# A change to a kernel

A Trainium2 kernel in Tile. Each change is traced through the code before it is run; then its result is given, and at the end why.

## The inputs

From the reference program:

~~~python
D_MODEL = 2048
BATCH = 1
SEQ = 256
DEPTH = 1
DIFF_WIDTH = D_MODEL // 2
SB_WIDTH = D_MODEL - DIFF_WIDTH
DIFF_QK_DIM = 64
DIFF_V_DIM = 2 * DIFF_QK_DIM
DIFF_HEADS = DIFF_WIDTH // DIFF_V_DIM
SB_HEAD_DIM = 128
SB_HEADS = SB_WIDTH // SB_HEAD_DIM
D_FF = 4 * D_MODEL
ROPE_THETA = 500000.0
ROPE_FRACTION_DEN = 4
BLOCK_Q = 128
NORM_EPS = 1e-6
NEG_INF = -1e30
PROJ_SPLITS = (
    2 * DIFF_HEADS * DIFF_QK_DIM,
    2 * DIFF_HEADS * DIFF_QK_DIM,
    DIFF_HEADS * DIFF_V_DIM,
    SB_HEADS * SB_HEAD_DIM,
    SB_HEADS * SB_HEAD_DIM,
    SB_HEADS * SB_HEAD_DIM,
)
PROJ_WIDTH = sum(PROJ_SPLITS)
kernel_name = "hymba_diff_stickbreaking_hybrid"
_first_inputs = setup_inputs
_narrow_inputs = setup_inputs
_drawn_inputs = setup_inputs
def setup_inputs(seed: int = 0) -> dict:
    key = jax.random.key(seed)
    ks = jax.random.split(key, 16)
    f32 = jnp.float32
    def normal(k, shape, scale):
        return jax.random.normal(k, shape, f32) * scale
    return {
        "x": normal(ks[0], (BATCH, SEQ, D_MODEL), 1.0),
        "ln1": 1.0 + normal(ks[1], (DEPTH, D_MODEL), 0.02),
        "w_in": normal(ks[2], (DEPTH, D_MODEL, PROJ_WIDTH), D_MODEL ** -0.5),
        "lambda_q1": normal(ks[3], (DEPTH, DIFF_QK_DIM), 0.1),
        "lambda_k1": normal(ks[4], (DEPTH, DIFF_QK_DIM), 0.1),
        "lambda_q2": normal(ks[5], (DEPTH, DIFF_QK_DIM), 0.1),
        "lambda_k2": normal(ks[6], (DEPTH, DIFF_QK_DIM), 0.1),
        "diff_head_norm": 1.0 + normal(ks[7], (DEPTH, DIFF_V_DIM), 0.02),
        "sb_head_norm": 1.0 + normal(ks[8], (DEPTH, SB_HEAD_DIM), 0.02),
        "w_out": normal(ks[9], (DEPTH, DIFF_WIDTH + SB_WIDTH, D_MODEL), (DIFF_WIDTH + SB_WIDTH) ** -0.5),
        "ln2": 1.0 + normal(ks[10], (DEPTH, D_MODEL), 0.02),
        "w_mlp_in": normal(ks[11], (DEPTH, D_MODEL, D_FF), D_MODEL ** -0.5),
        "w_mlp_out": normal(ks[12], (DEPTH, D_FF, D_MODEL), 0.2 * D_FF ** -0.5),
        "ln_f": 1.0 + normal(ks[13], (D_MODEL,), 0.02),
    }
def setup_inputs(seed=0):
    import zlib
    import numpy as np
    out = dict(_first_inputs(seed))
    spreads = {}
    factors = {'ln1': 2.785,
     'lambda_q1': 4.798,
     'lambda_k1': 3.482,
     'lambda_q2': 8.0,
     'diff_head_norm': 6.236,
     'sb_head_norm': 5.155,
     'ln2': 8.0,
     'ln_f': 2.775}
    for name, (base, spread) in spreads.items():
        noise = np.random.default_rng([zlib.crc32(name.encode()), seed]).standard_normal(out[name].shape)
        drawn = base * np.exp(spread * noise) if base else spread * noise
        out[name] = jnp.asarray(drawn.astype(out[name].dtype))
    for name, factor in factors.items():
        out[name] = (out[name] * factor).astype(out[name].dtype)
    return out
def setup_inputs(seed=0):
    out = dict(_narrow_inputs(seed))
    wider = {'lambda_q2': 12.0, 'diff_head_norm': 3.85, 'sb_head_norm': 3.8, 'ln_f': 3.12}
    for name, times in wider.items():
        mean = out[name].mean()
        out[name] = (mean + times * (out[name] - mean)).astype(out[name].dtype)
    return out
def setup_inputs(seed=0):
    import zlib
    import numpy as np
    out = dict(_drawn_inputs(seed))
    spreads = {}
    factors = {'lambda_q2': 6.33}
    for name, (base, spread) in spreads.items():
        noise = np.random.default_rng([zlib.crc32(name.encode()), seed]).standard_normal(out[name].shape)
        drawn = base * np.exp(spread * noise) if base else spread * noise
        out[name] = jnp.asarray(drawn.astype(out[name].dtype))
    for name, factor in factors.items():
        out[name] = (out[name] * factor).astype(out[name].dtype)
    return out
~~~

## The kernel

This version passes the check below.

~~~python
import math
from collections import deque
from contextlib import ExitStack
import concourse.bass as bass
import concourse.tile as tile
from concourse import mybir
from concourse.masks import make_identity
from concourse._compat import with_exitstack
F32 = mybir.dt.float32
F32R = mybir.dt.float32r
BF16 = mybir.dt.bfloat16
AF = mybir.ActivationFunctionType
ALU = mybir.AluOpType
AX = mybir.AxisListType
PSUM = bass.MemoryType.PSUM
P = 128
S = 256
D = 2048
DFF = 4 * D
NT = S // P
KT = D // P
NB = 512
CK = 4
HK = 2
HG = 4
EPS = 1e-6
TINY = 1e-36
NEG = -1e30
BIG = 2.0 ** 95
FMAX = 3.4028235e38
LN_IN = 2.0 ** -32
LN_OUT = -16.0 * math.log(2.0)
LAM_INIT = 0.8 - 0.6 * math.exp(-0.3 * 0)
W_BUFS = 3
S_BUFS = 4
AHEAD = 3
@with_exitstack
def tile_hybrid_layer(
    ctx: ExitStack,
    tc: tile.TileContext,
    x: bass.AP,
    ln1: bass.AP,
    w_in: bass.AP,
    lambda_q1: bass.AP,
    lambda_k1: bass.AP,
    lambda_q2: bass.AP,
    lambda_k2: bass.AP,
    diff_head_norm: bass.AP,
    sb_head_norm: bass.AP,
    w_out: bass.AP,
    ln2: bass.AP,
    w_mlp_in: bass.AP,
    w_mlp_out: bass.AP,
    ln_f: bass.AP,
    rope: bass.AP,
    out: bass.AP,
):
    nc = tc.nc
    nc.scalar.preload_act_table_set("natural_log_exp_and_others")
    cpool = ctx.enter_context(tc.tile_pool(name="cpool", bufs=1))
    wpool = ctx.enter_context(tc.tile_pool(name="wpool", bufs=W_BUFS))
    spool = ctx.enter_context(tc.tile_pool(name="spool", bufs=S_BUFS))
    apool = ctx.enter_context(tc.tile_pool(name="apool", bufs=16))
    tiny = ctx.enter_context(tc.tile_pool(name="tiny", bufs=4))
    x_v = x[0].rearrange("(t p) c -> p t c", p=P)
    xt = [cpool.tile([P, NT, NB], F32, tag=f"x{nb}", name=f"x{nb}") for nb in range(4)]
    rows1 = cpool.tile([KT, P], F32, name="rows1")
    rows2 = cpool.tile([KT + 2, P], F32, name="rows2")
    lamv = cpool.tile([P, 4, 64], F32, name="lamv")
    rope_t = cpool.tile([P, NT, 2, 16], F32, name="rope_t")
    def small_loads():
        nc.sync.dma_start(rows2[0:KT, :], ln2[0].rearrange("(k p) -> k p", p=P))
        nc.sync.dma_start(rows2[KT:KT + 1, :], diff_head_norm)
        nc.sync.dma_start(rows2[KT + 1:KT + 2, :], sb_head_norm)
        nc.sync.dma_start(rope_t, rope)
        for i, l in enumerate((lambda_q1, lambda_k1, lambda_q2, lambda_k2)):
            nc.sync.dma_start(lamv[:, i, :], l[0].partition_broadcast(P))
    ident = cpool.tile([P, P], F32, name="ident")
    make_identity(nc, ident)
    one_c = cpool.tile([P, 1], F32, name="one_c")
    nc.vector.memset(one_c, 1.0)
    eps_c = cpool.tile([P, 1], F32, name="eps_c")
    nc.vector.memset(eps_c, EPS * LN_IN)
    lnout_c = cpool.tile([P, 1], F32, name="lnout_c")
    nc.vector.memset(lnout_c, LN_OUT)
    three_c = cpool.tile([P, 1], F32, name="three_c")
    nc.vector.memset(three_c, 3.0)
    identb = cpool.tile([P, P], BF16, name="identb")
    nc.gpsimd.tensor_copy(identb, ident)
    negtri = cpool.tile([P, P], F32, name="negtri")
    nc.gpsimd.memset(negtri, -1.0)
    nc.gpsimd.affine_select(out=negtri, in_=negtri, compare_op=ALU.is_ge, fill=0.0,
                            base=0, pattern=[[-1, P]], channel_multiplier=1)
    negone = cpool.tile([P, P], F32, name="negone")
    nc.gpsimd.memset(negone, -1.0)
    dmask = cpool.tile([P, 2 * P], BF16, name="dmask")
    smask = cpool.tile([P, 2 * P], BF16, name="smask")
    nc.gpsimd.memset(dmask, 0.0)
    nc.gpsimd.memset(smask, 0.0)
    for seg in (0, 1):
        sl = dmask[:, seg * P:(seg + 1) * P]
        nc.gpsimd.affine_select(out=sl, in_=sl, compare_op=ALU.is_ge, fill=NEG,
                                base=0, pattern=[[-1, P]], channel_multiplier=1)
        sl = smask[:, seg * P:(seg + 1) * P]
        nc.gpsimd.affine_select(out=sl, in_=sl, compare_op=ALU.is_ge, fill=NEG,
                                base=-1, pattern=[[1, P]], channel_multiplier=-1)
    negtri_r = cpool.tile([P, P], F32R, name="negtri_r")
    nc.vector.tensor_copy(negtri_r, negtri)
    def rsqrt_mean(ss, n, width, name, r, eps=EPS, most=FMAX):
        v = tiny.tile([P, n], F32, tag=f"v{n}", name=f"v_{name}")
        nc.vector.tensor_scalar(v, ss, 1.0 / width, eps, op0=ALU.mult, op1=ALU.add)
        nc.vector.tensor_scalar(v, v, TINY, BIG, op0=ALU.max, op1=ALU.min)
        lv = tiny.tile([P, n], F32, tag=f"lv{n}", name=f"lv_{name}")
        nc.scalar.activation(lv, v, AF.Ln, scale=LN_IN)
        r0 = tiny.tile([P, n], F32, tag=f"r0{n}", name=f"r0_{name}")
        nc.scalar.activation(r0, lv, AF.Exp, scale=-0.5, bias=lnout_c)
        a = tiny.tile([P, n], F32, tag=f"a{n}", name=f"a_{name}")
        nc.vector.scalar_tensor_tensor(a, v, -0.5, r0, op0=ALU.mult, op1=ALU.mult)
        nc.vector.tensor_tensor(a, a, r0, op=ALU.mult)
        nc.vector.scalar_tensor_tensor(a, a, 1.5, r0, op0=ALU.add, op1=ALU.mult)
        nc.vector.scalar_tensor_tensor(r, ss, most, a, op0=ALU.is_le, op1=ALU.mult)
    def split_pair(dst, ps, g, per_kt):
        if per_kt:
            for j in range(HK):
                pj = ps[:, j * S:(j + 1) * S]
                nc.scalar.activation(dst[:, j, 0, :], pj, AF.Copy, scale=g[:, j:j + 1])
                nc.vector.scalar_tensor_tensor(dst[:, j, 1, :], pj, g[:, j:j + 1],
                                               dst[:, j, 0, :].bitcast(F32),
                                               op0=ALU.mult, op1=ALU.subtract)
        else:
            pv = ps.rearrange("p (k s) -> p k s", k=HK)
            nc.scalar.activation(dst[:, :, 0, :], pv, AF.Copy, scale=g)
            nc.vector.scalar_tensor_tensor(dst[:, :, 1, :], pv, g,
                                           dst[:, :, 0, :].bitcast(F32),
                                           op0=ALU.mult, op1=ALU.subtract)
    jobs = []
    chunks = []
    def add_chunk(view, products, after=None, pools=None):
        c = len(chunks)
        chunks.append(view)
        nh = CK // HK
        for h in range(nh):
            jobs.append((c, h, products, after if h == nh - 1 else None, pools))
    wt = {}
    sp = {}
    mlp = {"n": 0}
    state = {"dma": 0, "conv": 0, "job": 0, "ahead": AHEAD}
    def issue_dma():
        c = state["dma"]
        if c < len(chunks):
            pool = mlp["w"] if "w" in mlp and c % 2 else wpool
            t = pool.tile([P, CK, NB], F32, tag="w", name=f"w{c}")
            if c == 0:
                for h in range(2):
                    cs = slice(h * S, (h + 1) * S)
                    nc.sync.dma_start(xt[0][:, :, cs], x_v[:, :, cs])
                    if h == 0:
                        nc.sync.dma_start(rows1, ln1[0].rearrange("(k p) -> k p", p=P))
                    nc.sync.dma_start(t[:, h * HK:(h + 1) * HK, :], chunks[0][:, h * HK:(h + 1) * HK, :])
            else:
                if c < len(xt):
                    nc.sync.dma_start(xt[c], x_v[:, :, c * NB:(c + 1) * NB])
                nc.sync.dma_start(t, chunks[c])
            if c == 1:
                small_loads()
            wt[c] = t
            state["dma"] += 1
    def issue_conv():
        i = state["conv"]
        if i >= len(jobs):
            return
        c, h, _, _, pools = jobs[i]
        state["conv"] += 1
        if c is None:
            return
        w = wt[c][:, h * HK:(h + 1) * HK, :]
        pool = mlp["split"] if "split" in mlp and i % 3 == 2 else spool
        ph, pl = pools or ((pool, "wh"), (pool, "wl"))
        wh = ph[0].tile([P, HK, NB], F32R, tag=ph[1], name=f"wh{i}")
        for j in (range(HK) if i == 0 else (slice(0, HK),)):
            state["wh"] = nc.scalar.copy(wh[:, j], w[:, j])
        wl = pl[0].tile([P, HK, NB], F32R, tag=pl[1], name=f"wl{i}")
        for j in (range(HK) if i == 0 else (slice(0, HK),)):
            state["wl"] = nc.vector.tensor_tensor(wl[:, j], w[:, j], wh[:, j].bitcast(F32), op=ALU.subtract)
        sp[i] = (wh, wl)
        if h == CK // HK - 1:
            del wt[c]
            issue_dma()
    side = deque()
    hooks = {}
    def tick(n=2):
        for task in list(side)[:n]:
            try:
                next(task)
            except StopIteration:
                side.remove(task)
    def run_jobs(upto, nside=2):
        while state["job"] < upto:
            i = state["job"]
            if i in hooks:
                hooks[i]()
            while state["conv"] < min(i + 1 + (state["ahead"] if i >= 6 else 1), len(jobs)):
                issue_conv()
            c, h, products, after, _ = jobs[i]
            products(h, *sp.pop(i, (None, None)))
            if after is not None:
                after()
            tick(nside)
            state["job"] += 1
    def products_acc(get_acc, act, k0, first, last):
        def f(h, wh, wl):
            acc = get_acc()
            for j in range(HK):
                kt = k0 + h * HK + j
                a = act(kt)
                for t in range(NT):
                    st = slice(t * P, (t + 1) * P)
                    s0 = first and h == 0 and j == 0
                    s1 = last and h == CK // HK - 1 and j == HK - 1
                    nc.tensor.matmul(acc[t], a[:, 0, st], wh[:, j, :], start=s0, stop=False)
                    nc.tensor.matmul(acc[t], a[:, 0, st], wl[:, j, :], start=False, stop=False)
                    state["mm"] = nc.tensor.matmul(acc[t], a[:, 1, st], wh[:, j, :], start=False, stop=s1)
        return f
    def products_T(get_acc, act, k0, done):
        def f(h, wh, wl):
            acc = get_acc()
            for i in range(NB // P):
                fs = slice(i * P, (i + 1) * P)
                for j in range(HK):
                    kt = k0 + h * HK + j
                    a = act(kt)
                    nc.tensor.matmul(acc[i], wh[:, j, fs], a.rearrange("p a s -> p (a s)"),
                                     start=kt == 0, stop=False, skip_group_check=True)
                    state["mm"] = nc.tensor.matmul(acc[i][:, S:2 * S], wl[:, j, fs], a[:, 0, :],
                                                   start=False, stop=kt == KT - 1, skip_group_check=True)
                if kt == KT - 1:
                    done(i)
        return f
    xs = [None] * (KT // HK)
    mixT = [None] * (KT // HK)
    def act_xs(kt):
        return xs[kt // HK][:, kt % HK]
    def act_mix(kt):
        return mixT[kt // HK][:, kt % HK]
    ps_acc = ctx.enter_context(tc.tile_pool(name="ps_acc", bufs=4, space=PSUM))
    ps_tp = ctx.enter_context(tc.tile_pool(name="ps_tp", bufs=1, space=PSUM))
    attn = ExitStack()
    ap_ = attn.enter_context(tc.tile_pool(name="attn", bufs=2))
    ps_sc = attn.enter_context(tc.tile_pool(name="ps_sc", bufs=1, space=PSUM))
    ps_o = attn.enter_context(tc.tile_pool(name="ps_o", bufs=1, space=PSUM))
    def norm_columns(rows, n, name):
        gps = ps_sc.tile([P, n], F32, tag="sc", name=f"ps_{name}")
        nc.tensor.transpose(gps, rows, ident[:n, :n])
        g = cpool.tile([P, n], F32, name=name)
        nc.vector.tensor_copy(g, gps)
        return g
    gT = {}
    ghd = cpool.tile([P, 1], F32, name="ghd")
    lamc = cpool.tile([P, 2], F32, name="lamc")
    epsc = cpool.tile([P, 1], F32, name="epsc")
    mostc = cpool.tile([P, 1], F32, name="mostc")
    ss1 = cpool.tile([P, NT, 4], F32, name="ss1")
    rstd1 = cpool.tile([P, NT], F32, name="rstd1")
    rstd_dq = cpool.tile([P, NT], F32, name="rstd_dq")
    rstd_row = {k: cpool.tile([P, S], F32, name=f"rstd_row_{k}") for k in ("sq", "sk")}
    def sumsq(dst, src, name):
        junk = cpool.tile([P, NB], F32, tag="junk", name=f"junk_{name}")
        nc.scalar.activation(junk, src, AF.Square, accum_out=dst)
    def x_columns(nb):
        def f():
            if nb == 0:
                gT[1] = norm_columns(rows1, KT, "g1T")
            for p2 in (2 * nb, 2 * nb + 1):
                pool, tag = ((ps_tp, "tp"), (ps_o, "o"))[p2 % 2]
                tp = pool.tile([P, HK * S], F32, tag=tag, name=f"xtp{p2}")
                for j in range(HK):
                    kt = p2 * HK + j
                    for t in range(NT):
                        nc.tensor.transpose(tp[:, j * S + t * P:j * S + (t + 1) * P],
                                            xt[nb][:, t, (kt % 4) * P:(kt % 4 + 1) * P], ident)
                xs[p2] = apool.tile([P, HK, 2, S], F32R, tag="act", name=f"xs{p2}")
                split_pair(xs[p2], tp, gT[1][:, p2 * HK:(p2 + 1) * HK], True)
        return f
    for nb in range(4):
        hooks[max(0, 2 * nb - 1)] = x_columns(nb)
    def x_norm():
        for nb in range(4):
            for t in range(NT):
                sumsq(ss1[:, t, nb:nb + 1], xt[nb][:, t, :], f"x{nb}{t}")
        ss1t = tiny.tile([P, NT], F32, tag="sst", name="ss1t")
        nc.vector.tensor_reduce(ss1t, ss1, axis=AX.X, op=ALU.add)
        rsqrt_mean(ss1t, NT, D, "rstd1", rstd1)
        nc.vector.tensor_scalar_mul(rstd_dq, rstd1, 64.0 ** -0.5)
        dg = ap_.tile([P, NT, P], F32, tag="on", name="rstd_diag", bufs=1)
        for t in range(NT):
            nc.vector.tensor_scalar_mul(dg[:, t, :], ident, rstd1[:, t:t + 1])
        rp = ps_sc.tile([P, S], F32, tag="sc", name="rstd_row_ps")
        nc.tensor.matmul(rp, negone, dg.rearrange("p t s -> p (t s)"), start=True, stop=True)
        nc.vector.tensor_scalar_mul(rstd_row["sk"], rp, -1.0)
        nc.vector.tensor_scalar_mul(rstd_row["sq"], rp, -(128.0 ** -0.5))
    def parameters():
        g = norm_columns(rows2, KT + 2, "g2T")
        gT[2] = g
        nc.vector.tensor_scalar_mul(ghd, g[:, KT:KT + 1], 1.0 - LAM_INIT)
        lamp = cpool.tile([P, 2, 64], F32, name="lamp")
        nc.vector.tensor_tensor(lamp, lamv[:, 0::2, :], lamv[:, 1::2, :], op=ALU.mult)
        lams = cpool.tile([P, 2], F32, name="lams")
        nc.vector.tensor_reduce(lams, lamp, axis=AX.X, op=ALU.add)
        lame = cpool.tile([P, 2], F32, name="lame")
        nc.scalar.activation(lame, lams, AF.Exp)
        neglam = cpool.tile([P, 1], F32, name="neglam")
        nc.vector.scalar_tensor_tensor(neglam, lame[:, 1:2], -LAM_INIT, lame[:, 0:1],
                                       op0=ALU.add, op1=ALU.subtract)
        size = cpool.tile([P, 1], F32, name="lamsize")
        nc.vector.scalar_tensor_tensor(size, neglam, -1.0, neglam, op0=ALU.mult, op1=ALU.max)
        nc.vector.tensor_scalar_max(size, size, 1.0)
        c = lamc[:, 0:1]
        nc.vector.reciprocal(c, size)
        nc.vector.tensor_tensor(lamc[:, 1:2], neglam, c, op=ALU.mult)
        nc.vector.scalar_tensor_tensor(epsc, c, EPS, c, op0=ALU.mult, op1=ALU.mult)
        nc.vector.scalar_tensor_tensor(mostc, c, FMAX, c, op0=ALU.mult, op1=ALU.mult)
    def x_norm_parameters():
        with ExitStack() as st:
            st.enter_context(tc.issue_after(state["wh"].ins))
            st.enter_context(tc.issue_after(state["wl"].ins))
            st.enter_context(tc.issue_after(state["mm"].ins))
            x_norm()
            parameters()
    hooks[6] = x_norm_parameters
    grp = {}
    def prep_task(kind):
        src = grp[kind, "src"]
        v = src.rearrange("p t (g c) -> p t g c", c=64)
        cs = rope_t[:, :, 0:1, :]
        sn = rope_t[:, :, 1:2, :]
        ro = ap_.tile([P, NT, 8, 16], F32, tag="ro", name=f"ro_{kind}", bufs=1)
        rs = ap_.tile([P, NT, 8, 16], F32, tag="rs", name=f"rs_{kind}", bufs=1)
        for t in range(NT):
            nc.vector.tensor_tensor(ro[:, t, :, 0:8], v[:, t, :, 8:16],
                                    sn[:, t, :, 0:8].broadcast_to([P, 8, 8]), op=ALU.mult)
            nc.vector.tensor_tensor(ro[:, t, :, 8:16], v[:, t, :, 0:8],
                                    sn[:, t, :, 8:16].broadcast_to([P, 8, 8]), op=ALU.mult)
            nc.vector.tensor_tensor(rs[:, t], v[:, t, :, 0:16],
                                    cs[:, t].broadcast_to([P, 8, 16]), op=ALU.mult)
            nc.vector.tensor_tensor(v[:, t, :, 0:16], ro[:, t], rs[:, t], op=ALU.add)
        yield
        dst = ap_.tile([P, HG, S], F32, tag="qkT", name=f"T_{kind}", bufs=4)
        for hp in range(HG // 2):
            tp = ps_tp.tile([P, 2 * S], F32, tag="tp", name=f"tp_{kind}_{hp}")
            for hh in range(2):
                h = hp * 2 + hh
                for t in range(NT):
                    nc.tensor.transpose(tp[:, hh * S + t * P:hh * S + (t + 1) * P],
                                        src[:, t, h * P:(h + 1) * P], ident)
            yield
            nc.vector.tensor_copy(dst[:, hp * 2:hp * 2 + 2, :],
                                  tp.rearrange("p (h s) -> p h s", h=2))
        grp[kind] = dst
    def finish_pair(o, g, kt2, name, **norm):
        ov = o.rearrange("p (g c) -> p g c", c=P)
        sq = ap_.tile([P, 4, P], F32, tag="sq", name=f"sq_{name}", bufs=1)
        nc.scalar.activation(sq, ov, AF.Square)
        ss = tiny.tile([P, 4], F32, tag="hss", name=f"hss_{name}")
        nc.vector.tensor_reduce(ss, sq, axis=AX.X, op=ALU.add)
        r = tiny.tile([P, 4], F32, tag="hr", name=f"hr_{name}")
        rsqrt_mean(ss, 4, P, name, r, **norm)
        on = ap_.tile([P, 4, P], F32, tag="on", name=f"on_{name}", bufs=1)
        nc.vector.tensor_tensor(on, ov, r.unsqueeze(2).broadcast_to([P, 4, P]), op=ALU.mult)
        yield
        tp = ps_tp.tile([P, 2 * S], F32, tag="tp", name=f"mtp_{name}")
        for i in range(4):
            nc.tensor.transpose(tp[:, i * P:(i + 1) * P], on[:, i, :], ident)
        yield
        mixT[kt2] = apool.tile([P, HK, 2, S], F32R, tag="act", name=f"mixT{kt2}")
        split_pair(mixT[kt2], tp, g, False)
    def diff_task(gi):
        while f"dk{gi}" not in grp:
            yield
        qT, kT, v = grp[f"dq{gi}"], grp[f"dk{gi}"], grp[f"dv{gi}", "src"]
        for h in range(HG):
            nm = f"d{gi}{h}"
            sc = ps_sc.tile([P, 2, 512], F32, tag="sc", name=f"sc_{nm}")
            for m in range(2):
                dm = slice(m * 64, (m + 1) * 64)
                nc.tensor.matmul(sc[:, m, P:3 * P], identb, dmask, start=True, stop=False,
                                 skip_group_check=True)
                nc.tensor.matmul(sc[:, m, 0:S], qT[dm, h, P:S], kT[dm, h, 0:S],
                                 start=False, stop=False, skip_group_check=True)
                nc.tensor.matmul(sc[:, m, S:S + P], qT[dm, h, 0:P], kT[dm, h, 0:P],
                                 start=False, stop=True, skip_group_check=True)
            yield
            nm4 = tiny.tile([P, 2, 2], F32, tag="nmax", name=f"nmax_{nm}")
            nc.vector.tensor_reduce(nm4[:, 1, :], sc[:, :, 0:S], axis=AX.X, op=ALU.max, negate=True)
            nc.vector.tensor_reduce(nm4[:, 0, :], sc[:, :, S:S + P], axis=AX.X, op=ALU.max, negate=True)
            e = ap_.tile([P, 2, 3 * P], F32, tag="e", name=f"e_{nm}", bufs=3)
            es = tiny.tile([P, 2, 2], F32, tag="es", name=f"es_{nm}")
            segs = {1: slice(0, S), 0: slice(S, S + P)}
            for qt in (1, 0):
                for m in range(2):
                    nc.scalar.activation(e[:, m, segs[qt]], sc[:, m, segs[qt]], AF.Exp,
                                         bias=nm4[:, qt, m:m + 1],
                                         accum_out=es[:, qt, m:m + 1])
            er = tiny.tile([P, 2, 2], F32, tag="er", name=f"er_{nm}")
            nc.vector.reciprocal(er, es)
            nc.vector.tensor_tensor(er, er, lamc.unsqueeze(1).broadcast_to([P, 2, 2]), op=ALU.mult)
            w = e[:, 0, :]
            for qt in (1, 0):
                s = segs[qt]
                nc.vector.tensor_scalar_mul(e[:, 1, s], e[:, 1, s], er[:, qt, 1:2])
                nc.vector.scalar_tensor_tensor(w[:, s], w[:, s], er[:, qt, 0:1], e[:, 1, s],
                                               op0=ALU.mult, op1=ALU.add)
            yield
            tp = ps_tp.tile([P, 2 * S], F32, tag="tp", name=f"wtp_{nm}")
            for i in range(3):
                nc.tensor.transpose(tp[:, i * P:(i + 1) * P], w[:, i * P:(i + 1) * P], ident)
            wT = ap_.tile([P, 3 * P], F32, tag="wT", name=f"wT_{nm}")
            nc.scalar.copy(wT, tp[:, :3 * P])
            yield
            if h % 2 == 0:
                o = ps_o.tile([P, 512], F32, tag="o", name=f"o_{nm}")
            pv_products(o, h, [wT[:, S:S + P]], [wT[:, 0:P], wT[:, P:S]], v)
            if h % 2 == 1:
                yield
                yield from finish_pair(o, ghd, (gi * HG + h) // 2, nm, eps=epsc, most=mostc)
    def pv_products(o, h, lhs0, lhs1, v):
        for qt, lhs in ((0, lhs0), (1, lhs1)):
            c0 = ((h % 2) * 2 + qt) * P
            for kb, l in enumerate(lhs):
                nc.tensor.matmul(o[:, c0:c0 + P], l, v[:, kb, h * P:(h + 1) * P],
                                 start=kb == 0, stop=kb == len(lhs) - 1)
    def sb_task(gi):
        while f"sk{gi}" not in grp:
            yield
        qT, kT = grp[f"sq{gi}"], grp[f"sk{gi}"]
        for hp in range(HG // 2):
            nm = f"s{gi}{hp}"
            sc = ps_sc.tile([P, 2, 512], F32, tag="sc", name=f"sc_{nm}")
            for hh in range(2):
                h = hp * 2 + hh
                nc.tensor.matmul(sc[:, hh, P:3 * P], identb, smask, start=True, stop=False,
                                 skip_group_check=True)
                for i, (kb, qt) in enumerate(((0, 1), (0, 0), (1, 1))):
                    nc.tensor.matmul(sc[:, hh, i * P:(i + 1) * P], kT[:, h, kb * P:(kb + 1) * P],
                                     qT[:, h, qt * P:(qt + 1) * P],
                                     start=False, stop=False, skip_group_check=True)
            yield
            z = sc[:, :, :3 * P]
            t = ap_.tile([P, 2, 3 * P], F32, tag="e", name=f"t_{nm}", bufs=3)
            nc.scalar.activation(t, z, AF.Abs)
            nc.scalar.activation(t, t, AF.Exp, scale=-1.0)
            nc.scalar.activation(t, t, AF.Ln, bias=one_c)
            nc.vector.scalar_tensor_tensor(t, z, 0.0, t, op0=ALU.max, op1=ALU.add)
            th = ap_.tile([P, 2, 3 * P], F32R, tag="th", name=f"th_{nm}", bufs=1)
            tl = ap_.tile([P, 2, 3 * P], F32R, tag="tl", name=f"tl_{nm}", bufs=1)
            nc.scalar.copy(th, t)
            nc.vector.tensor_tensor(tl, t, th.bitcast(F32), op=ALU.subtract)
            yield
            yield
            for hh in range(2):
                nc.tensor.matmul(sc[:, hh, 0:P], negone, t[:, hh, 2 * P:3 * P],
                                 start=False, stop=False, skip_group_check=True)
                nc.tensor.matmul(sc[:, hh, 0:3 * P], negtri_r, th[:, hh, :],
                                 start=False, stop=False, skip_group_check=True)
                nc.tensor.matmul(sc[:, hh, 0:3 * P], negtri_r, tl[:, hh, :],
                                 start=False, stop=True, skip_group_check=True)
            yield
            a = ap_.tile([P, 2, 3 * P], F32, tag="e", name=f"a_{nm}", bufs=3)
            nc.scalar.activation(a, z, AF.Exp)
            while (f"sv{gi}", "src") not in grp:
                yield
            yield
            v = grp[f"sv{gi}", "src"]
            o = ps_o.tile([P, 512], F32, tag="o", name=f"o_{nm}")
            for hh in range(2):
                pv_products(o, hp * 2 + hh, [a[:, hh, P:2 * P]], [a[:, hh, 0:P], a[:, hh, 2 * P:3 * P]], v)
            yield
            yield from finish_pair(o, gT[2][:, KT + 1:KT + 2], KT // HK // 2 + (gi * HG + hp * 2) // 2, nm)
    cols = {"dq": 0, "dk": 1024, "dv": 2048, "sq": 3072, "sk": 4096, "sv": 5120}
    order = [f"{k}{g}" for g2 in ("d", "s") for g in range(2) for k in (g2 + "q", g2 + "k", g2 + "v")]
    def proj_T_block(kind):
        c0 = cols[kind[:2]] + int(kind[2]) * NB
        acc = {}
        dst = {}
        def get_acc():
            if not acc:
                for i in range(HG):
                    acc[i] = ps_acc.tile([P, NB], F32, tag="acc", name=f"acc_{kind}{i}")
                dst[0] = ap_.tile([P, HG, S], F32, tag="qkT", name=f"T_{kind}", bufs=4)
            return acc
        def done(i):
            t1 = ap_.tile([P, S], F32, tag="t1", name=f"t1_{kind}{i}", bufs=1)
            nc.scalar.copy(t1, acc[i][:, S:2 * S])
            nc.vector.tensor_tensor(t1, acc[i][:, 0:S], t1, op=ALU.add)
            nc.vector.tensor_tensor(dst[0][:, i, :], t1, rstd_row[kind[:2]], op=ALU.mult)
        def after():
            grp[kind] = dst[0]
            if kind[1] == "k":
                side.append(sb_task(int(kind[2])))
        for c in range(KT // CK):
            view = w_in[0, c * CK * P:(c + 1) * CK * P, c0:c0 + NB].rearrange("(k p) n -> p k n", p=P)
            add_chunk(view, products_T(get_acc, act_xs, c * CK, done), after if c == KT // CK - 1 else None)
    def proj_block(kind):
        c0 = cols[kind[:2]] + int(kind[2]) * NB
        acc = {}
        def get_acc():
            if not acc:
                for t in range(NT):
                    acc[t] = ps_acc.tile([P, NB], F32, tag="acc", name=f"acc_{kind}{t}")
            return acc
        def after():
            isv = kind[1] == "v"
            dst = ap_.tile([P, NT, NB], F32, tag="v" if isv else "qk", name=f"src_{kind}",
                           bufs=2)
            sc_ = rstd_dq if kind[1] == "q" else rstd1
            for t in range(NT):
                nc.scalar.activation(dst[:, t, :], acc[t], AF.Copy, scale=sc_[:, t:t + 1])
            grp[kind, "src"] = dst
            if not isv:
                side.append(prep_task(kind))
            if kind[:2] == "dv":
                side.append(diff_task(int(kind[2])))
        for c in range(KT // CK):
            view = w_in[0, c * CK * P:(c + 1) * CK * P, c0:c0 + NB].rearrange("(k p) n -> p k n", p=P)
            add_chunk(view, products_acc(get_acc, act_xs, c * CK, c == 0, c == KT // CK - 1),
                      after if c == KT // CK - 1 else None)
    for kind in order:
        (proj_T_block if kind[:2] in ("sq", "sk") else proj_block)(kind)
    n_proj = len(jobs)
    oacc = {}
    def get_oacc(nb):
        def f():
            if nb not in oacc:
                oacc[nb] = [ps_acc.tile([P, NB], F32, tag="acc", name=f"oacc{nb}{t}") for t in range(NT)]
            return oacc[nb]
        return f
    ss2 = cpool.tile([P, NT, 4], F32, name="ss2")
    xs2 = [None] * (KT // HK)
    def x2_task(nb):
        for p2 in range(nb * 2, nb * 2 + 2):
            tp = ps_tp.tile([P, HK * S], F32, tag="tp", name=f"x2tp{p2}")
            for j in range(HK):
                kt = p2 * HK + j
                for t in range(NT):
                    nc.tensor.transpose(tp[:, j * S + t * P:j * S + (t + 1) * P],
                                        xt[nb][:, t, (kt % 4) * P:(kt % 4 + 1) * P], ident)
            yield
            xs2[p2] = apool.tile([P, HK, 2, S], F32R, tag="act", name=f"xs2_{p2}")
            split_pair(xs2[p2], tp, gT[2][:, p2 * HK:(p2 + 1) * HK], True)
    def oafter(nb):
        def f():
            for t in range(NT):
                nc.vector.tensor_tensor(xt[nb][:, t, :], xt[nb][:, t, :], oacc[nb][t], op=ALU.add)
            side.append(x2_task(nb))
            for t in range(NT):
                sumsq(ss2[:, t, nb:nb + 1], xt[nb][:, t, :], f"x2{nb}{t}")
        return f
    def out_chunk(nb, c):
        view = w_out[0, c * CK * P:(c + 1) * CK * P, nb * NB:(nb + 1) * NB].rearrange("(k p) n -> p k n", p=P)
        last = c == KT // CK - 1
        add_chunk(view, products_acc(get_oacc(nb), act_mix, c * CK, c == 0, last),
                  oafter(nb) if last else None)
    for nb in (0, 1):
        for c in range(KT // CK - 1):
            out_chunk(nb, c)
    n_out0 = len(jobs)
    for nb in (0, 1):
        out_chunk(nb, KT // CK - 1)
    for nb in (2, 3):
        for c in range(KT // CK):
            out_chunk(nb, c)
    n_out = len(jobs)
    def act_xs2(kt):
        while xs2[kt // HK] is None:
            tick()
        return xs2[kt // HK][:, kt % HK]
    def bank(name):
        i = mlp["n"] % 7
        mlp["n"] += 1
        pool = mlp["ps"] if i < 3 else ps_acc
        return pool.tile([P, NB], F32, tag="acc", name=name)
    FQ = 4
    FG = DFF // FQ // NB
    aT = {}
    ss3 = cpool.tile([P, NT, 5], F32, name="ss3")
    rs2 = {}
    def in_group(q, g):
        f0 = (q * FG + g) * NB
        acc = {}
        def get_acc():
            if not acc:
                for i in range(NB // P):
                    acc[i] = bank(f"ia{q}{g}{i}")
            return acc
        def evacuate(i):
            nm = f"{q}{g}{i}"
            kt = g * 4 + i
            if i % 2 == 0:
                pair = apool.tile([P, HK, 2, S], F32R, tag="act", name=f"aT{nm}")
                aT[q, kt // 2] = pair
            pair = aT[q, kt // 2]
            t1 = mlp["sb"].tile([P, S], F32, tag="t1", name=f"t1_{nm}")
            nc.scalar.copy(t1, acc[i][:, S:2 * S])
            s = mlp["sb"].tile([P, S], F32, tag="s", name=f"s_{nm}")
            nc.vector.tensor_tensor(s, acc[i][:, 0:S], t1, op=ALU.add)
            nc.vector.scalar_tensor_tensor(s, s, 0.0, s, op0=ALU.max, op1=ALU.mult)
            nc.scalar.copy(pair[:, i % 2, 0, :], s)
            nc.vector.tensor_tensor(pair[:, i % 2, 1, :], s, pair[:, i % 2, 0, :].bitcast(F32),
                                    op=ALU.subtract)
        for c in range(KT // CK):
            view = w_mlp_in[0, c * CK * P:(c + 1) * CK * P, f0:f0 + NB].rearrange("(k p) n -> p k n", p=P)
            add_chunk(view, products_T(get_acc, act_xs2, c * CK, evacuate))
    def out_group(q, nb):
        acc = {}
        def get_acc():
            if not acc:
                for t in range(NT):
                    acc[t] = bank(f"ma{q}{nb}{t}")
            return acc
        def act(kt):
            return aT[q, kt // 2][:, kt % 2]
        def after():
            for t in range(NT):
                residual(nb, t, acc[t], slice(0, NB))
                if q == FQ - 1:
                    square_sum(nb, t, slice(0, NB), nb)
                    nc.vector.tensor_tensor(xt[nb][:, t, :], xt[nb][:, t, :],
                                            lnf_t[:, nb * NB:(nb + 1) * NB], op=ALU.mult)
        r0 = q * (DFF // FQ)
        views = [w_mlp_out[0, r0 + c * CK * P:r0 + (c + 1) * CK * P,
                           nb * NB:(nb + 1) * NB].rearrange("(k p) n -> p k n", p=P)
                 for c in range(KT // CK)]
        if (q, nb) != (FQ - 1, 3):
            for c in range(KT // CK):
                add_chunk(views[c], products_acc(get_acc, act, c * CK, c == 0, c == KT // CK - 1),
                          after if c == KT // CK - 1 else None)
            return
        kept = {}
        half = NB // 2
        def passes(o, t, cs, kt, w):
            a = act(kt)
            wh, wl = w
            st = slice(t * P, (t + 1) * P)
            j = kt % HK
            nc.tensor.matmul(o, a[:, 0, st], wh[:, j, cs], start=kt == 0, stop=False)
            nc.tensor.matmul(o, a[:, 0, st], wl[:, j, cs], start=False, stop=False)
            nc.tensor.matmul(o, a[:, 1, st], wh[:, j, cs], start=False, stop=kt == KT - 1)
        def first_token_tile(c):
            def f(h, wh, wl):
                kept[c * (CK // HK) + h] = (wh, wl)
                for j in range(HK):
                    passes(get_acc()[0], 0, slice(0, NB), c * CK + h * HK + j, (wh, wl))
            return f
        def first_done():
            residual(nb, 0, acc[0], slice(0, NB))
            base = square_base(0, nb)
            square_sum(nb, 0, slice(0, NB), nb)
            finish_tokens(0, base)
        def second_token_tile(hc):
            def f(h, wh, wl):
                o = acc[1] if hc == 0 else bank("ma_last")
                cs = slice(hc * half, (hc + 1) * half)
                for kt in range(KT):
                    passes(o[:, :half], 1, cs, kt, kept[kt // HK])
                residual(nb, 1, o[:, :half], cs)
                if hc == 1:
                    base = square_base(1, nb + 1)
                square_sum(nb, 1, cs, nb + hc)
                if hc == 1:
                    finish_tokens(1, base)
            return f
        act_tag = (apool, "act")
        for c in range(KT // CK):
            add_chunk(views[c], first_token_tile(c), first_done if c == KT // CK - 1 else None,
                      (act_tag, act_tag) if c < 2 else None)
        for hc in range(2):
            jobs.append((None, 0, second_token_tile(hc), None, None))
    def residual(nb, t, acc, cs):
        y = xt[nb][:, t, cs]
        nc.vector.scalar_tensor_tensor(y, acc, rs2["r"][:, t:t + 1], y, op0=ALU.mult, op1=ALU.add)
    def square_sum(nb, t, cs, i):
        y = xt[nb][:, t, cs]
        junk = cpool.tile([P, NB], F32, tag="junk", name=f"junk3{nb}{t}{i}")
        nc.scalar.activation(junk[:, cs], y, AF.Square, accum_out=ss3[:, t, i:i + 1])
    def square_base(t, n):
        b = tiny.tile([P, 1], F32, tag="sqb", name=f"sqb{t}")
        nc.vector.tensor_reduce(b, ss3[:, t, 0:n], axis=AX.X, op=ALU.add)
        return b
    def finish_tokens(t, base):
        last = ss3[:, t, 3 + t:4 + t]
        vm = tiny.tile([P, 1], F32, tag="fvm", name=f"fvm{t}")
        nc.vector.tensor_scalar(vm, last, base, BIG, op0=ALU.add, op1=ALU.min)
        lv = tiny.tile([P, 1], F32, tag="flv", name=f"flv{t}")
        nc.scalar.activation(lv, vm, AF.Ln, bias=eps_c, scale=LN_IN / D)
        r0 = tiny.tile([P, 1], F32, tag="fr0", name=f"fr0{t}")
        nc.scalar.activation(r0, lv, AF.Exp, scale=-0.5, bias=lnout_c)
        v = tiny.tile([P, 1], F32, tag="fv", name=f"fv{t}")
        nc.vector.tensor_scalar(v, vm, 1.0 / D, EPS, op0=ALU.mult, op1=ALU.add)
        ok = tiny.tile([P, 1], F32, tag="fok", name=f"fok{t}")
        nc.vector.tensor_scalar(ok, last, base, FMAX, op0=ALU.add, op1=ALU.is_le)
        nc.vector.tensor_scalar_mul(ok, ok, -0.5)
        a = tiny.tile([P, 1], F32, tag="fa", name=f"fa{t}")
        nc.vector.tensor_tensor(a, v, r0, op=ALU.mult)
        nc.vector.scalar_tensor_tensor(a, a, r0, three_c, op0=ALU.mult, op1=ALU.subtract)
        rf = cpool.tile([P, 1], F32, tag=f"rf{t}", name=f"rf{t}")
        nc.vector.scalar_tensor_tensor(rf, a, r0, ok, op0=ALU.mult, op1=ALU.mult)
        o_v = out[0, t * P:(t + 1) * P, :]
        h = NB // 2
        pieces = [(nc.vector, 0, 0, h), (nc.scalar, 1, 0, NB), (nc.vector, 0, h, NB), (nc.vector, 2, 0, NB),
                  (nc.vector, 3, 0, NB)]
        for eng, nb, c0, c1 in pieces:
            y = xt[nb][:, t, c0:c1]
            cs = slice(nb * NB + c0, nb * NB + c1)
            if nb == 3:
                nc.vector.scalar_tensor_tensor(y, y, rf, lnf_t[:, cs], op0=ALU.mult, op1=ALU.mult)
            elif eng is nc.scalar:
                nc.scalar.activation(y, y, AF.Copy, scale=rf)
            else:
                nc.vector.tensor_scalar_mul(y, y, rf)
            (nc.scalar if eng is nc.scalar else nc.sync).dma_start(o_v[:, cs], y)
    for q in range(FQ):
        for g in range(FG):
            in_group(q, g)
        for nb in range(4):
            out_group(q, nb)
    for _ in range(W_BUFS):
        issue_dma()
    run_jobs(n_out0)
    while any(m is None for m in mixT):
        tick()
    attn.close()
    mlp["sb"] = ctx.enter_context(tc.tile_pool(name="mlp_sb", bufs=3))
    mlp["ps"] = ctx.enter_context(tc.tile_pool(name="mlp_ps", bufs=3, space=PSUM))
    lnf_t = mlp["sb"].tile([P, D], F32, tag="lnf", name="lnf_t", bufs=1)
    nc.sync.dma_start(lnf_t, ln_f.partition_broadcast(P))
    mlp["w"] = ctx.enter_context(tc.tile_pool(name="mlp_w", bufs=W_BUFS))
    mlp["split"] = ctx.enter_context(tc.tile_pool(name="mlp_split", bufs=2))
    for _ in range(W_BUFS):
        issue_dma()
    state["ahead"] = AHEAD + 2
    run_jobs(n_out)
    ss2t = cpool.tile([P, NT], F32, name="ss2t")
    nc.vector.tensor_reduce(ss2t, ss2, axis=AX.X, op=ALU.add)
    rr2 = cpool.tile([P, NT], F32, name="rr2")
    nc.vector.tensor_scalar(rr2, ss2t, 1.0 / D, EPS, op0=ALU.mult, op1=ALU.add)
    nc.vector.reciprocal(rr2, rr2)
    rs2["r"] = rr2
    run_jobs(len(jobs))
def _rope_table():
    import numpy as np
    inv = np.float32(500000.0) ** (-np.arange(0, 16, 2, dtype=np.float32) / np.float32(16))
    ang = np.arange(S, dtype=np.float32)[:, None] * inv.astype(np.float32)[None, :]
    c, s = np.cos(ang.astype(np.float64)), np.sin(ang.astype(np.float64))
    t = np.stack([np.concatenate([c, c], 1), np.concatenate([-s, s], 1)], 1).astype(np.float32)
    return np.ascontiguousarray(t.reshape(NT, P, 2, 16).transpose(1, 0, 2, 3))
_INS = ['x', 'ln1', 'w_in', 'lambda_q1', 'lambda_k1', 'lambda_q2', 'lambda_k2', 'diff_head_norm',
        'sb_head_norm', 'w_out', 'ln2', 'w_mlp_in', 'w_mlp_out', 'ln_f']
_OUTS = [((1, 256, 2048), 'float32')]
def kernel(**inputs):
    import numpy as _np
    import concourse.bacc as _bacc
    import concourse.tile as _tile
    from concourse import mybir as _mybir
    from concourse.bass_utils import run_bass_kernel_spmd as _run
    nc = _bacc.Bacc("TRN2", target_bir_lowering=False, num_devices=1)
    arrays, args = {}, []
    tensors = [(name, inputs[name]) for name in _INS] + [("rope", _rope_table())]
    for name, a in tensors:
        a = _np.ascontiguousarray(a)
        arrays[f"in_{name}_dram"] = a
        args.append(nc.dram_tensor(f"in_{name}_dram", a.shape, _mybir.dt.from_np(a.dtype), kind="ExternalInput").ap())
    for i, (shape, dtype) in enumerate(_OUTS):
        dt = _mybir.dt.from_np(_np.dtype(dtype))
        args.append(nc.dram_tensor(f"out_{i}_dram", shape, dt, kind="ExternalOutput").ap())
    with _tile.TileContext(nc, schedule_with_timeline_sim=True) as tc:
        tile_hybrid_layer(tc, *args)
    r = _run(nc, [arrays], core_ids=[0])
    got = tuple(r.results[0][f"out_{i}_dram"] for i in range(len(_OUTS)))
    return got[0]
~~~

## The check

Each version is built for the chip and then run in the instruction-level simulator with its race detector on. The run must end, and the outputs must be finite and agree with the reference within bounds. A version can fail by a data race, a semaphore race, a deadlock, NaN or inf, wrong values, a read of memory that it has not written, or a refusal by the build. The simulator fills memory that was never written with NaN and refuses most reads of bytes that still belong to an earlier tile. Tile gives a tile its slot at its first write; tiles of one tag take their slots in the order in which the code first writes them, while other ready work may be reordered; a deadlock over slots is found when the kernel is built.

## Change 1, to the kernel above

~~~diff
--- before.py
+++ after.py
@@ -33,6 +33,7 @@
 LAM_INIT = 0.8 - 0.6 * math.exp(-0.3 * 0)
 W_BUFS = 3
 S_BUFS = 4
+WARM0, WARM1 = 5, 3
 AHEAD = 3
 @with_exitstack
 def tile_hybrid_layer(
@@ -75,6 +76,8 @@
         nc.sync.dma_start(rope_t, rope)
         for i, l in enumerate((lambda_q1, lambda_k1, lambda_q2, lambda_k2)):
             nc.sync.dma_start(lamv[:, i, :], l[0].partition_broadcast(P))
+    idle = cpool.tile([P, NB], BF16, name="idle")
+    nc.vector.memset(idle, 0.0)
     ident = cpool.tile([P, P], F32, name="ident")
     make_identity(nc, ident)
     one_c = cpool.tile([P, 1], F32, name="one_c")
@@ -161,7 +164,7 @@
                 if c < len(xt):
                     nc.sync.dma_start(xt[c], x_v[:, :, c * NB:(c + 1) * NB])
                 nc.sync.dma_start(t, chunks[c])
-            if c == 1:
+            if c == 3:
                 small_loads()
             wt[c] = t
             state["dma"] += 1
@@ -199,7 +202,7 @@
             i = state["job"]
             if i in hooks:
                 hooks[i]()
-            while state["conv"] < min(i + 1 + (state["ahead"] if i >= 6 else 1), len(jobs)):
+            while state["conv"] < min(i + 1 + state["ahead"], len(jobs)):
                 issue_conv()
             c, h, products, after, _ = jobs[i]
             products(h, *sp.pop(i, (None, None)))
@@ -255,6 +258,10 @@
         nc.vector.tensor_copy(g, gps)
         return g
     gT = {}
+    def keep_clock_up(n, name):
+        warm = ps_acc.tile([P, NB], F32, tag="acc", name=f"warm_{name}")
+        for _ in range(n):
+            nc.tensor.matmul(warm, idle[:, :P], idle, start=True, stop=True)
     ghd = cpool.tile([P, 1], F32, name="ghd")
     lamc = cpool.tile([P, 2], F32, name="lamc")
     epsc = cpool.tile([P, 1], F32, name="epsc")
@@ -266,23 +273,20 @@
     def sumsq(dst, src, name):
         junk = cpool.tile([P, NB], F32, tag="junk", name=f"junk_{name}")
         nc.scalar.activation(junk, src, AF.Square, accum_out=dst)
-    def x_columns(nb):
-        def f():
-            if nb == 0:
-                gT[1] = norm_columns(rows1, KT, "g1T")
-            for p2 in (2 * nb, 2 * nb + 1):
-                pool, tag = ((ps_tp, "tp"), (ps_o, "o"))[p2 % 2]
-                tp = pool.tile([P, HK * S], F32, tag=tag, name=f"xtp{p2}")
-                for j in range(HK):
-                    kt = p2 * HK + j
-                    for t in range(NT):
-                        nc.tensor.transpose(tp[:, j * S + t * P:j * S + (t + 1) * P],
-                                            xt[nb][:, t, (kt % 4) * P:(kt % 4 + 1) * P], ident)
-                xs[p2] = apool.tile([P, HK, 2, S], F32R, tag="act", name=f"xs{p2}")
-                split_pair(xs[p2], tp, gT[1][:, p2 * HK:(p2 + 1) * HK], True)
-        return f
-    for nb in range(4):
-        hooks[max(0, 2 * nb - 1)] = x_columns(nb)
+    def x_pair(p2):
+        if p2 == 0:
+            gT[1] = norm_columns(rows1, KT, "g1T")
+        pool, tag = ((ps_tp, "tp"), (ps_o, "o"))[p2 % 2]
+        tp = pool.tile([P, HK * S], F32, tag=tag, name=f"xtp{p2}")
+        for j in range(HK):
+            kt = p2 * HK + j
+            for t in range(NT):
+                nc.tensor.transpose(tp[:, j * S + t * P:j * S + (t + 1) * P],
+                                    xt[kt // 4][:, t, (kt % 4) * P:(kt % 4 + 1) * P], ident)
+        if p2 == 0:
+            keep_clock_up(WARM1, "b")
+        xs[p2] = apool.tile([P, HK, 2, S], F32R, tag="act", name=f"xs{p2}")
+        split_pair(xs[p2], tp, gT[1][:, p2 * HK:(p2 + 1) * HK], True)
     def x_norm():
         for nb in range(4):
             for t in range(NT):
@@ -326,7 +330,7 @@
             st.enter_context(tc.issue_after(state["mm"].ins))
             x_norm()
             parameters()
-    hooks[6] = x_norm_parameters
+    hooks[KT // HK - 1] = x_norm_parameters
     grp = {}
     def prep_task(kind):
         src = grp[kind, "src"]
@@ -724,6 +728,16 @@
             out_group(q, nb)
     for _ in range(W_BUFS):
         issue_dma()
+    with tc.manual_schedule(engines={mybir.EngineType.PE, mybir.EngineType.Activation, mybir.EngineType.DVE}):
+        state["ahead"] = 0
+        keep_clock_up(WARM0, "a")
+        x_pair(0)
+        issue_conv()
+        for i in range(KT // HK - 1):
+            x_pair(i + 1)
+            issue_conv()
+            run_jobs(i + 1)
+    state["ahead"] = AHEAD
     run_jobs(n_out0)
     while any(m is None for m in mixT):
         tick()
~~~

### Trace

1. The hunks in order.
   - WARM0, WARM1 = 5, 3.
   - `idle`: a new cpool tile [128, 512] BF16, 1024 B per partition, with a DVE memset.
   - `small_loads()` moves from chunk 1 to chunk 3 (rows2, rope_t, lamv).
   - `run_jobs` drops its `i >= 6` limit on conversion depth.
   - `keep_clock_up` takes an "acc" bank from ps_acc and writes it with PE matmuls.
   - `x_columns` and its hooks become `x_pair(p2)` (tags tp, o, sc, act).
   - The norm hook moves from job 6 to job 7.
   - The first seven jobs run inside `tc.manual_schedule` on PE, Activation and DVE, with `ahead` 0.

2. Does `idle` fit? Bytes per partition, small tiles padded to 32 B.
   - cpool before the change: xt 16384, rows 1024, lamv 1024, rope_t 256, ident 512, four constants 128, identb 256, negtri/negone/dmask/smask/negtri_r 2560. That makes 22144.
   - ghd, lamc, epsc and mostc 128; ss1, rstd1 and rstd_dq 96; rstd_row 2048; junk 2048; g1T and g2T 160; lamp 512; its four small companions 128; ss2, ss3, ss2t, rr2 and two rf 224. cpool is 27488.
   - wpool 3 x 8192 = 24576. spool 4 x 8192 = 32768. apool 16 x 4096 = 65536. tiny has 21 tags x 4 x 32 = 2688.
   - attn: on 2048, qkT 16384, ro and rs 2048, sq 2048, e 9216, wT 3072, th and tl 6144, t1 1024, v and qk 16384. Sum 58368.
   - Total before: 211424. After: 212448. The Trainium skill's SBUF page gives about 208 KiB usable, so about 400 B remain.
   - The MLP phase replaces 58368 with 14336 + 24576 + 16384 = 55296, which is smaller. It fits, narrowly; the word "about" in that limit leaves a small doubt.

3. Are the warm operands legal and written? `nc.vector.memset(idle, 0.0)` precedes every read. `idle[:, :P]` is BF16 [128,128] and `idle` is [128,512], so the output is 512 fp32, one whole bank, which the Trainium skill's PSUM page allows. Every warm matmul has `start=True`, so none adds onto old contents. The result is never read, and zeros times zeros give no NaN.

4. Do the warm tiles exhaust ps_acc? It has four one-bank slots; ps_tp 1, ps_sc 2 and ps_o 1 fill the other four. warm_a takes one, warm_b the second, and acc_dq00 and acc_dq01 the third and fourth at job 0. The next block, dk0, needs two more at job 8. Both warm tiles have only PE writers, finished earlier in PE order, so their release waits on nothing later. The slots are free by then.

5. Does every x and weight byte arrive before its reader in the trace? Three `issue_dma` calls load chunks 0 to 2 with xt[0..2] and rows1. The first `issue_conv` does job 0 (c=0, h=0). The second, at i=0, does job 1 (h=1), deletes wt[0] and calls `issue_dma` for c=3, which loads xt[3] and then runs `small_loads`. `x_pair(6)` reads xt[24//4 = 6//... ] with kt = 12, hence `kt // 4` = 3.

6. Correction to the index in step 5: for p2=6, kt = 12 and 13, so xt[3]; for p2=7, kt = 14 and 15, again xt[3]; p2=2 gives kt 4 and 5, xt[1]. Those reads come after the xt[3] load at i=0. rope_t, rows2 and lamv are first read in `x_norm_parameters` or later, at job 7, after their DMAs were traced.

7. Can the fixed order close a cycle?
   - PE order: five warm matmuls, g1T transpose, xtp0, three warm matmuls, xtp1, products of job 0, xtp2, products of job 1, up to xtp7, products of job 6.
   - First trip: ACT does xs0 high parts, wh0, xs1, wh1; DVE does g1T copy, xs0 low parts, wl0, xs1, wl1. Job 0 then reads xs[0], wh0 and wl0, all earlier in program order.
   - Middle trip, i=3: `x_pair(4)` needs the tp bank of xtp2, whose readers (split of xs2) are earlier. wh4 takes the fifth spool use, so it needs wh0 released; its last reader, job 0, was traced at i=0.
   - Last trip, i=6: `x_pair(7)` needs the o bank of xtp5, read earlier; wh7 needs job 3, traced at i=3. `run_jobs(7)` runs job 6.
   - Chunk 3's w slot waits for the conversions of jobs 0 and 1, all earlier on ACT and DVE; SP is outside the fixed set, and its x1, w1, x2, w2 loads do not wait on those conversions. Every wait points backwards in the code, so no cycle forms.

8. Does `run_jobs` with `ahead` 0 skip or repeat a conversion? At i=0 conv is 2, already above min(1, …), so nothing more is issued. After the loop conv is 8 and job is 7. No `hooks` key lies below 7, and `side` is empty, so `tick` does nothing. `ahead` returns to 3; at job 7 conversions 8 to 10 follow, four live wh tiles (7 to 10) in four slots. wh10 needs job 6, already traced. It holds.

9. Is rstd ready for dq0's evacuation? One block has four chunks of two jobs, so dq0 is jobs 0 to 7 and `after` runs at job 7. `hooks[7]` runs before job 7's products and traces `rstd_dq` and `rstd1`, so `after` reads written bytes. `state["wh"]`, `["wl"]` are job 7's conversions and `["mm"]` job 6's last matmul, all issued, so `issue_after` points backwards. Job 7's act_xs reads xs[7], set by `x_pair(7)`.

10. Is anything racing on shared banks? xtp tiles alternate tp and o, and each next use waits for both split readers through Tile's tracking. g1T uses sc and is copied by DVE before rstd_row_ps reuses it. xs takes 8 of apool's 16 slots. The warm_b matmuls write their own bank, not xtp0's. Numerically the products and their summation order are unchanged.

11. Weighing: no fault was met. The riskiest new access is the fixed PE/ACT/DVE order against the single tp and o banks and the four wh slots; it closes because `run_jobs(i + 1)` runs within each trip, tracing job i before a later conversion needs its slot. The remaining doubts are the roughly 400 B of SBUF margin and the behaviour of `manual_schedule`, which is not printed. The forecast is a pass.

Verdict before the run: it passes the check (chance of passing: 83 in 100).

### Result

The version passed the check.

## Why change 1 passed

A near version read memory that it had not written, or went out of bounds:

~~~text
RuntimeError: Attempt to read data for sbuf tensor rstd_dq_140 (id: 32) accessed memory that's uninitialized
~~~

From that version to this one:

~~~diff
--- before.py
+++ after.py
@@ -331,5 +331,5 @@
             x_norm()
             parameters()
-    hooks[KT // HK] = x_norm_parameters
+    hooks[KT // HK - 1] = x_norm_parameters
     grp = {}
     def prep_task(kind):
~~~

The riskiest spot is when `x_norm_parameters` is traced relative to the first projection block's evacuation. Block dq0 has KT // CK = 4 chunks of two jobs, so it is jobs 0 to 7, and its `after` runs inside job 7. That `after` issues `nc.scalar.activation(dst[:, t, :], acc[t], AF.Copy, scale=sc_[:, t:t + 1])` with `sc_ = rstd_dq`. In `run_jobs`, `hooks[i]()` runs before `products` and `after`, so `hooks[KT // HK - 1]`, which is hooks[7], writes `rstd1` and `rstd_dq` ahead of that read.

The near version used `hooks[KT // HK]`, hooks[8]. Job 7's `after` was then traced before any writer of `rstd_dq`, so no dependency could hold the read back, and the message names exactly that tensor, `rstd_dq_140`, as uninitialized. The rule is Tile's: a read takes its order from writes already traced. Seven is also the first job outside the manual block, which runs jobs 0 to 6 and in which the load of xt[3] that the hook needs is traced.

On a chip. No chip run of this version is shown, and a pass in the simulator leaves that open.

The trace in hindsight. The forecast was right. Step 9 decided it: dq0 is jobs 0 to 7, and the hook at 7 precedes job 7's `after`; the near version's message confirms it. Step 5 is false in "`x_pair(6)` reads xt[24//4": for p2 = 6 the index is 12 // 4 = 3, as the rest of that sentence says and step 6 confirms. Step 5 also left out that at i=0 `run_jobs` adds no conversion; step 8 supplies that. The sum in step 2 (212448 B, about 400 B spare) rested on an approximate limit; the run settles that the build accepts it. Step 7 rested on `manual_schedule`, whose code is not printed; the pass settles that this order builds and ends in the simulator.

To carry over. When a change moves a hook that writes a scale or statistic, count the jobs of the first block that reads it and check that the hook is traced before that block's evacuation.
